# A change to a kernel

A Trainium2 kernel in raw Bass. Each change is traced through the code before it is run; then its result is given, and at the end why.

## The inputs

From the reference program:

~~~python
D_MODEL = 1024
BATCH = 1
SEQ = 256
DEPTH = 2
N_MIXERS = 2
N_MAMBA = (DEPTH + 1) // 2
N_MOBA = DEPTH // 2
SSM_EXPAND = 2
SSM_D_INNER = SSM_EXPAND * D_MODEL
SSM_HEAD_DIM = 64
SSM_HEADS = SSM_D_INNER // SSM_HEAD_DIM
SSM_GROUPS = 8
SSM_HEADS_PER_GROUP = SSM_HEADS // SSM_GROUPS
SSM_STATE = 128
SSM_CONV = 4
SSM_CHUNK = 256
SSM_CONV_DIM = SSM_D_INNER + 2 * SSM_GROUPS * SSM_STATE
SSM_IN_DIM = SSM_D_INNER + SSM_CONV_DIM + SSM_HEADS
ATTN_HEAD_DIM = 64
ATTN_HEADS = D_MODEL // ATTN_HEAD_DIM
MOBA_BLOCK = 256
MOBA_TOPK = 3
MOBA_Q_CHUNK = 16
ALIBI_MAX_BIAS = 8.0
D_FF = 2816
RMS_EPS = 1e-6
N_CONV_LAYERS = (DEPTH + N_MIXERS - 1) // N_MIXERS
N_NSA_LAYERS = DEPTH // N_MIXERS
CONV_WIDTH = 31
N_HEADS = 16
HEAD_DIM = 64
N_KV = 4
GROUP = N_HEADS // N_KV
ROT_DIM = HEAD_DIM // 4
ROPE_THETA = 500000.0
CMP_LEN = 32
CMP_STRIDE = 16
CMP_HIDDEN = 256
SEL_LEN = 64
SEL_TOPK = 16
WINDOW = 512
Q_BLOCK = 128
FFN_CONV_WIDTH = 3
EPS = 1e-6
PROJ_COLS = sum(PROJ_SIZES)
def setup_inputs(seed=0):
    out = dict(first_inputs(seed))
    for name, value in second_inputs(seed + 1).items():
        if name != "x":
            out[name + "_2"] = value
    return out
def setup_inputs(seed=0):
    import zlib
    import numpy as np
    out = dict(_drawn_inputs(seed))
    spreads = {}
    factors = {'ssm_conv_b': 6.036,
     'ssm_d': 4.882,
     'ssm_norm_w': 2.967,
     'conv_b_pw1_2': 3.838,
     'conv_ln_b_2': 4.021,
     'nsa_q_norm_2': 8.0,
     'nsa_kc_norm_2': 8.0,
     'nsa_ks_norm_2': 8.0,
     'nsa_kw_norm_2': 8.0,
     'nsa_pe_k_2': 8.0,
     'ffn_b_dw_2': 4.318}
    for name, (base, spread) in spreads.items():
        noise = np.random.default_rng([zlib.crc32(name.encode()), seed]).standard_normal(out[name].shape)
        drawn = base * np.exp(spread * noise) if base else spread * noise
        out[name] = __import__('jax').numpy.asarray(drawn.astype(out[name].dtype))
    for name, factor in factors.items():
        out[name] = (out[name] * factor).astype(out[name].dtype)
    return out
~~~

## The kernel

This version passes the check below. Parts that the changes do not touch are left out, as marked.

~~~python
from contextlib import ExitStack
import numpy as np
import concourse.bass as bass
from concourse import mybir
F32 = mybir.dt.float32
BF16 = mybir.dt.bfloat16
F32R = mybir.dt.float32r
ALU = mybir.AluOpType
ACT = mybir.ActivationFunctionType
AX_X = mybir.AxisListType.X
P = 128
L = 256
D = 1024
KD = D // P
# ... lines 15 to 17 left out
INNER = 2048
KI = INNER // P
SH = 32
GRP = 8
HPG = SH // GRP
AH = 16
HD = 64
NB = 3
NCMP = 15
EPS = 1e-6
TRI = L + P
SLOT = 2048
RING = 6
MRING = 3
GATE_SLOT = 8
MSLOTS = 12
NMOD = 6
MOD_ORDER = list(range(8)) + list(range(12, 24)) + list(range(8, 12)) + list(range(24, 72))
FOLD_AT = (2, 4, 7)
FSLOTS = 3 * PAIRS
LAYERS = [("ffn0", FSLOTS), ("ssm", 24 + 8), ("ffn1", FSLOTS), ("ffn2", FSLOTS), ("moba", 12 + 4),
          ("ffn3", FSLOTS), ("conf", 8 + 4), ("cffn0", FSLOTS), ("nsa", 10 + 4 + 4), ("cffn1", FSLOTS)]
AT_SLOT = {}
SLOTS = 0
for _name, _n in LAYERS:
    AT_SLOT[_name] = SLOTS
# ... lines 44 to 63 left out
def constants():
# ... lines 65 to 71 left out
    tri = [(s0 + i[:, None] <= t[None, :]).astype(np.float32) for s0 in (0, P)]
    put("tri", np.concatenate([tri[0], tri[1][:, P:]], 1))
    sq = np.concatenate([1 - tri[0], (1 - tri[1])[:, P:]], 1) * np.float32(-1e30)
# ... lines 75 to 101 left out
        self.eng, self.sem, self.n, self.off = eng, sem, 0, 0
    def link(self, ins, behind=0):
        ins.then_inc(self.sem, 1)
        self.n += 1
        self.eng.wait_ge(self.sem, self.n + self.off - behind)
def build(nc, x_in, c_in, vec_in, small_in, con_in, mod_in, w_in, out):
    with ExitStack() as ctx:
        def sb(name, shape, dt=F32):
            return ctx.enter_context(nc.sbuf_tensor(name, shape, dt))
        def sem(name):
            return ctx.enter_context(nc.semaphore(name))
        ring = sb("ring", [P, RING, SLOT])
        mring = sb("mring", [P, MRING, 2, D])
# ... lines 115 to 117 left out
        ones = sb("ones", [P, P])
# ... lines 119 to 122 left out
        H = sb("H", [P, KD, L])
        rstd = sb("rstd", [P, 2 * L])
# ... lines 125 to 130 left out
        ARENA = 24000
        arena_at = nc.sbuf_base
        arena = sb("arena", [P, ARENA])
        def part(at, *shape):
            n = int(np.prod(shape))
            assert at + n <= ARENA
            v = arena[:, at:at + n]
            if len(shape) == 2:
                return v.rearrange("p (a b) -> p a b", a=shape[0])
            if len(shape) == 3:
                return v.rearrange("p (a b c) -> p a b c", a=shape[0], b=shape[1])
            return v
        def rounded(name, at, *shape):
            assert at + int(np.prod(shape)) <= ARENA
            return nc.alloc_sbuf_tensor_at(name, [P, *shape], F32R, offset=arena_at + 4 * at)
        act_buf = part(0, 2, L)
        hid_hi = rounded("hid_hi", 2 * L, 4, L)
        hid_lo = rounded("hid_lo", 6 * L, 4, L)
        H_hi = rounded("H_hi", 10 * L, KD, L)
        H_lo = nc.alloc_sbuf_tensor_at("H_lo", [P, KD, L], F32R, offset=h_at)
        SPLIT_AT = [ARENA - 2 * SLOT * i for i in (1, 2, 3)]
        w_hi = [rounded(f"w_hi{i}", a, SLOT) for i, a in enumerate(SPLIT_AT)]
        w_lo = [rounded(f"w_lo{i}", a + SLOT, SLOT) for i, a in enumerate(SPLIT_AT)]
        Z = part(0, KI, L)
        XBC = part(KI * L, 2 * KI, L)
# ... lines 156 to 176 stand in the diff
        V = part(4096, 2, D)
        O = part(6144, KD, L)
        LAG = 3
        PBUF = LAG + 1
        def pairs_of(at, n):
            return part(at, n, 2, TRI)
        PT = pairs_of(8192, 2)
        nmax = part(8192 + 4 * TRI, PBUF, 2, 2)
        psum_ = part(8192 + 4 * TRI + 4 * PBUF, PBUF, 2, 2)
        HR = nc.alloc_sbuf_tensor_at("HR", [P, KD * L + 2 * L], F32, offset=h_at)
# ... lines 187 to 192 left out
        KS = part(10130, 2, L)
        KW = part(10642, 2, L)
        KC = part(11154, 2, L)
        VC = part(11666, 2, L)
# ... lines 197 to 217 left out
        taps = part(4864, TAPS, L)
        acc = ctx.enter_context(nc.psum_tensor("acc", [P, 4, 512], F32))
        up = ctx.enter_context(nc.psum_tensor("up", [P, 2, 512], F32))
        stat = ctx.enter_context(nc.psum_tensor("stat", [P, 512], F32))
# ... lines 222 to 229 stand in the diff
            return con[:, CON[name] + a:CON[name] + b]
        ident = cs("ident", 0, P)
        vec_landed, con_landed, small_landed, x_landed = (sem(s) for s in (
            "vec_landed", "con_landed", "small_landed", "x_landed"))
        slot_landed = [sem(f"slot_landed{i}") for i in range(RING)]
        mod_landed = [sem(f"mod_landed{i}") for i in range(MRING)]
        late_landed = [sem(f"late_landed{i}") for i in range(MRING)]
        slot_done = sem("slot_done")
        lead_ready = sem("lead_ready")
        sqz_used = sem("sqz_used")
# ... lines 240 to 242 left out
        mod_used = sem("mod_used")
# ... lines 244 to 250 left out
        sq_ready = sem("sq_ready")
# ... lines 252 to 257 left out
        pair_free = sem("pair_free")
# ... lines 259 to 268 left out
        misc_ready = sem("misc_ready")
        xt_ready = sem("xt_ready")
        misc_used = sem("misc_used")
        aux_v = sem("aux_v")
# ... lines 273 to 279 stand in the diff
        y_free = sem("y_free")
        score_ready = sem("score_ready")
        mask_done = sem("mask_done")
        max_ready = sem("max_ready")
# ... lines 284 to 324 left out
        def _(sp):
            sp.dma_start(cact[:, :], c_in).then_inc(c_landed, 16)
            sp.dma_start(vec[:, :], vec_in).then_inc(vec_landed, 16)
            def load_mod(n, m, wait):
                if wait is not None:
                    sp.wait_ge(mod_used, wait)
                sp.dma_start(mring[:, n % MRING, :, :], mod_in[m]).then_inc(mod_landed[n % MRING], 16)
# ... lines 332 to 334 left out
            sp.dma_start(con[:, :], con_in).then_inc(con_landed, 16)
            for n in range(MRING, GATE_SLOT):
                load_mod(n, n, n - MRING + 1)
            for j in range(RING):
                sp.dma_start(ring[:, j, :], w_in[j]).then_inc(slot_landed[j], 16)
            sp.dma_start(small[:, :], small_in).then_inc(small_landed, 16)
            with sp.Fori(1, SLOTS // RING) as it:
                for j in range(RING):
                    sp.wait_ge(slot_done, (it - 1) * RING + j + 1)
                    sp.dma_start(ring[:, j, :], w_in[it * RING + j]).then_inc(slot_landed[j], 16)
            sp.wait_ge(x_ready, XR["end"])
            sp.dma_start(out, X[:, :, :]).then_inc(out_stored, 16)
            sp.wait_ge(out_stored, 16)
        @block.gpsimd
        def _(pool):
            for n in range(GATE_SLOT, NMOD * MSLOTS):
                pool.wait_ge(mod_used, n - MRING + 1)
                pool.dma_start(mring[:, n % MRING, :, :], mod_in[MOD_ORDER[n]]).then_inc(late_landed[n % MRING], 16)
            def attention(units, base, Pb, out=None):
                def low(j):
                    pool.wait_ge(ohi_ready, base["o"] + j + 1)
                    pool.tensor_tensor(O_lo[:, j, :], O[:, j, :], O_hi[:, j, :].bitcast(F32), ALU.subtract).then_inc(h_ready, 1)
                units = list(units)
                per = len(units) // KD
                for u in range(len(units) + 1):
                    if u < len(units):
                        b = u % PBUF
                        pool.wait_ge(norm_ready, base["u"] + u + 1)
                        for tt, (c0, c1) in enumerate(((0, P), (P, TRI))):
                            ins = pool.tensor_tensor(Pb[b][:, :, c0:c1], Pb[b][:, :, c0:c1],
                                                     psum_[:, b, tt, :].unsqueeze(2).to_broadcast([P, 2, c1 - c0]),
                                                     ALU.mult)
                        ins.then_inc(p_ready, 1)
                    t = u - LAG - 3
                    if t >= 0 and (t + 1) % per == 0:
# ... lines 370 to 375 stand in the diff
                for tap in range(1, 31):
                    n = 30 * i + tap - 1
                    pool.wait_ge(tap_ready, 31 * i + tap + 1)
                    pool.tensor_tensor(CV[:, m, :], CV[:, m, :], taps[:, n % (TAPS - 1), :], ALU.add).then_inc(tap_added, 1)
# ... lines 380 to 382 left out
        def _(pe):
            state = dict(h=0, free=0, sq=0, misc=0, split=0, hid=0, rcp=0, presum=0, conv=0)
            mm = pe.matmul
            def landed(n, it=0):
                pe.wait_ge(slot_landed[n % RING], 16 * (n // RING + 1) + it * 16)
                return ring[:, n % RING, :]
            def sum_tiles(src, n, presum=True):
# ... lines 390 to 392 left out
                for m in range(n):
# ... lines 394 to 396 left out
                    if not presum or m:
                        pe.wait_ge(sq_ready, state["sq"])
# ... lines 399 to 482 left out
            def project_out(n0, src):
                for j in range(4):
                    w = landed(n0 + j)
                    for k in range(KD):
# ... lines 487 to 489 left out
                        for e in range(2):
                            ins = mm(acc[:, j, e * L:(e + 1) * L], w[:, k * L + e * P:k * L + (e + 1) * P],
                                     src[:, k, :], start=(k == 0 and e == 0), stop=(k == KD - 1),
                                     skip_group_check=True)
                    ins.then_inc(slot_done, 1)
            def misc_step(ins):
                ins.then_inc(misc_ready, 1)
                state["misc"] += 1
            def misc_wait():
                pe.wait_ge(misc_used, state["misc"])
            def ssm(n0):
                f0, s0 = state["free"], state["split"]
                pe.wait_ge(split_ready, s0 + 1)
                for k in range(KD):
                    state["h"] += 1
                    pe.wait_ge(h_ready, state["h"])
                    for tt in range(2):
                        dst, rows = misc[:, tt * SH:(tt + 1) * SH], slice(tt * P, (tt + 1) * P)
# ... lines 508 to 510 left out
                misc_step(ins)
                def pair_of(n, it=0):
                    pe.wait_ge(split_ready, s0 + n + 2 + it * RING)
                    if n >= 2:
                        pe.wait_ge(pair_free, f0 + n - 1 + it * RING)
                    for k in range(KD):
                        for e in range(2):
                            ins = three(up[:, n % 2, e * L:(e + 1) * L], buffer_of(n0, n % 2),
                                        slice(k * L + e * P, k * L + (e + 1) * P), H_hi_ssm[:, k, :], H_lo[:, k, :],
                                        start=(k == 0 and e == 0), stop=(k == KD - 1))
# ... lines 521 to 597 stand in the diff
                    for k in range(KI):
                        if m == 0:
                            state["h"] += 1
                            pe.wait_ge(h_ready, state["h"])
                        ins = three(acc_t(m), buffer_of(n0, 24 + m), slice(k * P, (k + 1) * P), Z_hi[:, k, :],
                                    Z_lo[:, k, :], start=(k == 0 and m % 2 == 0), stop=(k == KI - 1))
                    ins.then_inc(slot_done, 1)
                    if m == 0:
                        spread_root()
            def value_pairs(n0, count):
                for j in range(count):
                    pe.wait_ge(pair_free, state["free"] - 1)
                    w = landed(n0 + j)
                    for k in range(KD):
                        for tt in range(2):
                            ins = mm(up[:, state["free"] % 2, tt * L:(tt + 1) * L], H[:, k, tt * P:(tt + 1) * P],
                                     w[:, k * L:(k + 1) * L], start=(k == 0 and tt == 0), stop=(k == KD - 1),
                                     skip_group_check=True)
                    ins.then_inc(slot_done, 1)
                    state["free"] += 1
            def pairs(n0, count):
                for j in range(count):
                    if j >= 2:
                        pe.wait_ge(pair_free, state["free"] - 1)
                    pair(n0 + j, up[:, state["free"] % 2, :], H, first=(j == 0))
                    state["free"] += 1
            def attention(units, base, Pb, out=None):
# ... lines 625 to 627 left out
                for u in range(n + LAG + 1):
# ... lines 629 to 649 left out
                    if u >= LAG + 1:
# ... lines 651 to 655 left out
                        dst = [up[rows, a["tile"] % 2, 0:L] for e, rows in both]
# ... lines 657 to 702 left out
            def sum_tiles_plain(src):
                for i, m in enumerate(CONV_ORDER):
# ... lines 705 to 709 left out
                    ins = mm(stat[:, 0:L], ones[:, :], src[:, m, :], start=(i == 0), stop=(i == KD - 1),
                             skip_group_check=True)
# ... lines 712 to 857 left out
        def _(act):
            state = dict(x=0, h=0, xn=0, stat=0, free=0, hid=0, silu=0, dwc=0, misc=0, aux_v=0, mod=0)
            order = Chain(act, s_done)
            def root(width):
                state["stat"] += 1
                act.wait_ge(stat_ready, state["stat"])
                act.activation(rtok[:, :], stat[:, 0:2], ACT.Sqrt, scale=1.0 / width,
                               bias=eps[:, 0:1]).then_inc(root_ready, 1)
# ... lines 866 to 902 left out
            def ffn(n0, conv=False):
                high(n0, 2)
                def after(s, it):
# ... lines 906 to 918 left out
                    if f is not None:
                        act.wait_ge(pair_free, state["free"] + f + 1 + it * 4)
                        if f >= 2:
                            act.wait_ge(slot_done, n0 + 3 * (f // 2) - 1 + it * 6)
                        act.activation(hid_hi[:, f % 4, :], a, ACT.Copy).then_inc(hid_hi_ready, 1)
# ... lines 924 to 937 left out
            def ssm(n0):
                v, e, lnu, u = (soft[:, i].rearrange("p a h -> p (a h)") for i in range(4))
                f0, silu0 = state["free"], state["silu"]
                def lead(s):
                    act.wait_ge(slot_done, n0 + s + 1)
                    for t in range(2):
                        c = 2 * s + t
                        ins = act.activation(XBC[:, c, :], up[:, s % 2, t * L:(t + 1) * L], ACT.Identity,
                                             scale=v1("conv_w", 96 + c), bias=v1("conv_b", c))
                    ins.then_inc(lead_ready, 1)
                def silu(s):
                    act.wait_ge(pair_free, f0 + s + 1)
                    act.activation(XBC[:, 2 * s:2 * s + 2, :], XBC[:, 2 * s:2 * s + 2, :], ACT.Silu).then_inc(silu_ready, 1)
                aux_wait()
                act.activation(e, e, ACT.Exp).then_inc(aux_s, 1)
# ... lines 953 to 959 stand in the diff
                    else:
                        if s == 16:
                            silu(15)
                        act.wait_ge(slot_done, n0 + s + 1)
                        act.activation(Z[:, 2 * (s - 16):2 * (s - 16) + 2, :], up[:, s % 2, :].rearrange("p (a t) -> p a t", a=2),
                                       ACT.Silu).then_inc(pair_free, 1)
                    if s < 23:
# ... lines 967 to 988 stand in the diff
                for s in range(27, 32):
                    high(n0, s)
            def attention(units, base, Pb, out=None):
                n = len(list(units))
                per = n // KD
                def high_out(j):
                    act.wait_ge(o_taken, base["o"] + j + 1)
                    act.activation(O_hi[:, j, :], O[:, j, :], ACT.Copy).then_inc(ohi_ready, 1)
                for u in range(n + LAG):
                    if u >= LAG:
# ... lines 999 to 1002 left out
                        act.activation(PT[:, t % 2, :, :], acc[:, 2:4, 0:TRI], ACT.Copy).then_inc(pt_ready, 1)
                    if u < n:
                        act.wait_ge(max_ready, base["u"] + u + 1)
                        b = u % PBUF
                        for e in range(2):
                            for tt, (c0, c1) in enumerate(((0, P), (P, TRI))):
                                ins = act.activation(Pb[b][:, e, c0:c1], Pb[b][:, e, c0:c1], ACT.Exp,
                                                     bias=nmax[:, b, tt, e:e + 1], accum_out=psum_[:, b, tt, e:e + 1])
# ... lines 1011 to 1018 left out
            def evacuate(n, dst, scale=1.0):
                act.wait_ge(slot_done, n + 1)
                act.activation(dst, up[:, state["free"] % 2, :].rearrange("p (a t) -> p a t", a=2), ACT.Copy,
                               scale=scale).then_inc(pair_free, 1)
                state["free"] += 1
            def moba(n0):
                dst = [(Q[:, 2 * j:2 * j + 2, :], HD ** -0.5) for j in range(4)]
# ... lines 1026 to 1034 left out
            def conformer(n0):
                free0 = state["free"]
                todo = [(i, tap) for i in range(len(CONV_POOL)) for tap in range(31)]
                def products(count):
                    for i, tap in todo[:count]:
                        m, n = CONV_POOL[i], 30 * i + tap - 1
                        if tap == 0:
                            act.wait_ge(pair_free, free0 + m + 1)
                            act.activation(CV[:, m, :], UP[:, m, 0:L], ACT.Identity, scale=v1("w_dw", m),
                                           bias=v1("b_dw", m)).then_inc(tap_ready, 1)
# ... lines 1045 to 1050 left out
                for m in range(KD):
# ... lines 1052 to 1054 left out
                    act.activation(sgb[:, m % 2, :], up[:, state["free"] % 2, L:2 * L], ACT.Sigmoid,
                                   bias=v1("b_pw1", KD + m)).then_inc(silu_ready, 1)
# ... lines 1057 to 1066 left out
                for m in range(KD):
                    state["xn"] += 1
                    act.wait_ge(xn_ready, state["xn"])
                    act.activation(CV[:, m, :], CV[:, m, :], ACT.Silu, scale=v1("ln_g", m),
                                   bias=v1("ln_b", m)).then_inc(h_ready, 1)
                    state["h"] += 1
            def head_root(n):
                state["misc"] += 1
                act.wait_ge(misc_ready, state["misc"])
                act.activation(rstd[:, 0:n], misc[:, 0:n], ACT.Sqrt, scale=1.0 / HD,
                               bias=eps[:, 0:1]).then_inc(root_ready, 1)
            def nsa(n0):
# ... lines 1079 to 1082 left out
                dst = [Q[:, 2 * j:2 * j + 2, :] for j in range(4)] + [KS, KW, KC, VC]
                for j in range(8):
# ... lines 1085 to 1088 left out
                    if j == 6:
                        state["stat"] += 1
                        act.wait_ge(stat_ready, state["stat"])
                        act.activation(inv12, stat[:, 0:48], ACT.Sqrt, scale=1.0 / HD,
                                       bias=eps[:, 0:1]).then_inc(root_ready, 1)
# ... lines 1094 to 1154 left out
        def _(dve):
# ... lines 1156 to 1278 left out
            def ffn(n0, i=None, then=None, mod=None):
                low(n0, 2)
                links = 0 if i is None else 8
                def after(s, it):
                    f = hidden_tile(s)
                    if f is not None:
                        o, a = act_buf[:, f % 2, :], up[:, f % 2, 0:L]
                        if i is not None:
# ... lines 1287 to 1297 left out
                            dve.scalar_tensor_tensor(out=o[:, 2:L], in0=a[:, 0:L - 2], scalar=w[0], in1=o[:, 2:L],
                                                     op0=ALU.mult, op1=ALU.add).then_inc(dwc_ready, 1)
                        dve.wait_ge(silu_ready, state["silu"] + f + 1 + it * 4)
                        dve.tensor_tensor(o, o, up[:, f % 2, L:2 * L], ALU.mult).then_inc(pair_free, 1)
                    if s + 3 + 6 * (it if isinstance(it, int) else 0) < FSLOTS:
                        low(n0, s + 3, it)
                    if f is not None:
                        dve.wait_ge(hid_hi_ready, state["hid"] + f + 1 + it * 4)
                        dve.tensor_tensor(hid_lo[:, f % 4, :], o, hid_hi[:, f % 4, :].bitcast(F32),
                                          ALU.subtract).then_inc(hid_ready, 1)
# ... lines 1308 to 1327 left out
                update_ffn(n0, "gate" if i is None else "plain", then, square=i != 1)
            def misc_wait():
                state["misc"] += 1
                dve.wait_ge(misc_ready, state["misc"])
# ... lines 1332 to 1338 stand in the diff
                                       heads(v1("dt_bias", 0, SH)), ALU.add))
                dve.scalar_tensor_tensor(out=e, in0=v, scalar=-1.0, in1=v, op0=ALU.mult,
                                         op1=ALU.min).then_inc(aux_v, 1)
                dve.wait_ge(aux_s, 3)
                link(dve.tensor_scalar(u, e, 1.0, -1.0, ALU.add, ALU.add))
                link(dve.tensor_tensor(lnu, lnu, e, ALU.mult))
                link(dve.scalar_tensor_tensor(out=e, in0=u, scalar=0.0, in1=e, op0=ALU.is_equal, op1=ALU.mult))
                link(dve.tensor_scalar(u, u, 1e-30, None, ALU.max))
# ... lines 1347 to 1357 stand in the diff
                        for tap in range(1, 4):
                            for t in range(2):
                                c = 2 * s + t
                                o = XBC[:, c, tap:L]
                                ins = dve.scalar_tensor_tensor(out=o, in0=up[:, s % 2, t * L:(t + 1) * L - tap],
                                                               scalar=v1("conv_w", (3 - tap) * 32 + c), in1=o,
                                                               op0=ALU.mult, op1=ALU.add)
                                if tap == 3 and t == 1:
                                    ins.then_inc(pair_free, 1)
                                else:
                                    link(ins, behind=1)
                    else:
# ... lines 1370 to 1427 stand in the diff
                inverse_root()
                row = rstd[:, 0:L]
                link(dve.tensor_copy(row, stat[:, L:2 * L]))
                for m in range(KD):
                    if m % 2 == 0:
# ... lines 1433 to 1438 left out
                        dve.wait_ge(slot_done, n0 + 24 + m + 2)
# ... lines 1440 to 1507 left out
                    dve.scalar_tensor_tensor(out=UP[:, m, 30:30 + L], in0=up[:, state["free"] % 2, 0:L],
                                             scalar=v1("b_pw1", m), in1=sgb[:, m % 2, :], op0=ALU.add,
                                             op1=ALU.mult).then_inc(pair_free, 1)
# ... lines 1511 to 1716 left out
def kernel(x, c, norm_g, mod_w, mod_b, ffn_w_gate, ffn_w_up, ffn_w_down, ssm_w_in, ssm_conv_w, ssm_conv_b,
# ... lines 1718 to 1724 left out
    A = np.asarray
# ... lines 1726 to 1749 left out
    at = np.cumsum([0, 1024] + [256] * 6 + [48])
# ... lines 1751 to 1770 left out
    heads = [(j // 4 * 2 + half) * 4 + j % 4 for j in range(KD) for half in (0, 1)]
# ... lines 1772 to 1775 left out
        "ssm": wide(w_in[:, :, INNER:INNER + 4096]) + wide(w_in[:, :, :INNER]) + wide(ktiles(ssm_w_out[0]), P),
# ... lines 1777 to 1786 left out
    weights = np.stack([s for name, _ in LAYERS for s in stream[name]])
# ... lines 1788 to 1799 left out
~~~

## The check

Each version is built for the chip and then run in the instruction-level simulator with its race detector on. The run must end, and the outputs must be finite and agree with the reference within bounds. A version can fail by a data race, a semaphore race, a deadlock, NaN or inf, wrong values, a read of memory that it has not written, or a refusal by the build. The simulator fills memory that was never written with NaN and refuses most reads of bytes that still belong to an earlier tile. The race detector takes semaphore waits and drains, with what follows from them, as order. Queue order serves between TensorE's matmuls and transposes, except in the row-tile case below; on another engine it does not order a compute instruction's write after an earlier compute instruction's read, whatever the distance. It also counts as data races, when nothing orders them, two engines on one PSUM bank and 32-partition quadrant, reads included; two matmuls from different row tiles of one tiling mode into one bank and quadrant; and two Pool instructions in which different Q7 cores both read or both write the same 16 partitions, the cores being counted from each operand's start partition. A wait on an engine's compute instruction covers its earlier compute instructions. Most reads of SBUF or PSUM bytes last written under another tensor's name are refused, padding included.

## Change 1, to the kernel above

~~~diff
--- before.py
+++ after.py
@@ -156,21 +156,28 @@
         Z_lo = rounded("Z_lo", 0, KI, L)
         Z_hi = rounded("Z_hi", KI * L, KI, L)
         at = 3 * KI * L
-        tri_r = rounded("tri_r", at, TRI)
-        dta_hi = rounded("dta_hi", at + TRI, 2, SH)
-        dta_lo = rounded("dta_lo", at + TRI + 2 * SH, 2, SH)
-        dtT = part(at + TRI + 4 * SH, 4, SH)
-        acT = part(at + TRI + 8 * SH, 2, SH)
-        soft = part(at + TRI + 10 * SH, 4, 2, SH)
-        negA = part(at + TRI + 18 * SH, SH)
-        at += TRI + 19 * SH
+        cum_r = rounded("cum_r", at, TRI)
+        sel_r = rounded("sel_r", at + TRI, SH)
+        id_bf = nc.alloc_sbuf_tensor_at("id_bf", [P, P], BF16, offset=arena_at + 4 * (at + TRI + SH))
+        mask_bf = nc.alloc_sbuf_tensor_at("mask_bf", [P, P], BF16, offset=arena_at + 4 * (at + TRI + 3 * SH))
+        at += TRI + 5 * SH
+        dtT = part(at, 2, SH)
+        dta = part(at + 2 * SH, 2, 4 * SH)
+        nacT = part(at + 10 * SH, 2, SH)
+        soft = part(at + 12 * SH, 4, 2, SH)
+        negA = part(at + 20 * SH, SH)
+        at += 21 * SH
         H_hi_ssm = rounded("H_hi_ssm", at, KD, L)
         XT = part(at, 2, INNER)
         assert at + KD * L <= SPLIT_AT[1]
         dtw_hi = rounded("dtw_hi", 11200, KD, SH)
         dtw_lo = rounded("dtw_lo", 11456, KD, SH)
-        Wd = H.rearrange("p k t -> p (k t)")[:, 0:4 * TRI].rearrange("p (b t) -> p b t", b=4)
-        Yt = H.rearrange("p k t -> p (k t)")[:, 4 * TRI:4 * TRI + 2 * L].rearrange("p (b t) -> p b t", b=2)
+        WBUF = 3
+        Wd = part(at + 2 * INNER, WBUF, 2, TRI)
+        assert at + 2 * INNER + WBUF * 2 * TRI <= SPLIT_AT[0]
+        YBUF = 4
+        Yt = H[:, 0:YBUF, :]
+        sqz = H[:, YBUF:KD, :]
         Q = part(0, KD, L)
         K = part(2048, KD, L)
         QR = part(2048, KD, L)
@@ -222,8 +229,6 @@
         misc = ctx.enter_context(nc.psum_tensor("misc", [P, 512], F32))
         def acc_t(m):
             return acc[:, m // 2, (m % 2) * L:(m % 2 + 1) * L]
-        def sqz(m):
-            return rstd[:, (m % 2) * L:(m % 2 + 1) * L]
         def v1(name, col=0, n=1):
             return vec[:, VEC[name] + col:VEC[name] + col + n]
         def cs(name, a, b):
@@ -273,7 +278,11 @@
         aux_s = sem("aux_s")
         bc_ready = sem("bc_ready")
         cb_ready = sem("cb_ready")
-        seg_ready = sem("seg_ready")
+        sel_ready = sem("sel_ready")
+        cum_ready = sem("cum_ready")
+        xt_used = sem("xt_used")
+        zg_ready = sem("zg_ready")
+        sqz_ready = sem("sqz_ready")
         exp_ready = sem("exp_ready")
         w_ready = sem("w_ready")
         y_done = sem("y_done")
@@ -370,6 +379,20 @@
                         low(t // per)
                 for j in range((len(units) - LAG - 2) // per, KD):
                     low(j)
+            def ssm(n0):
+                pool.wait_ge(con_landed, 16)
+                pool.wait_ge(slot_done, n0)
+                pool.tensor_tensor(sel_r[:, :], ident[:, 0:SH], ident[:, SH:2 * SH], ALU.add)
+                pool.tensor_copy(id_bf[:, :], ident)
+                pool.tensor_copy(mask_bf[:, :], cs("mask_sq", 0, P)).then_inc(sel_ready, 1)
+                for m in range(KI):
+                    pool.wait_ge(y_free, m + 1)
+                    pool.tensor_tensor(Z[:, m, :], Z[:, m, :], Yt[:, m % YBUF, :], ALU.mult).then_inc(zg_ready, 1)
+                    pool.wait_ge(zg_ready, m + 1)
+                    if m >= KD - YBUF:
+                        pool.wait_ge(sqz_used, m - (KD - YBUF) + 1)
+                    pool.tensor_tensor(sqz[:, m % (KD - YBUF), :], Z[:, m, :], Z[:, m, :], ALU.mult).then_inc(sqz_ready, 1)
+            ssm(AT_SLOT["ssm"])
             attention(pairs_moba(), UNITS["moba"], Pb_moba)
             for i, m in enumerate(CONV_POOL):
                 pool.wait_ge(tap_ready, 31 * i + 1)
@@ -521,77 +544,81 @@
                     ins.then_inc(slot_done, 1)
                 for n in range(RING):
                     pair_of(n)
+                misc_wait()
+                tri0, tri1 = cs("tri", 0, L), cs("tri", L, TRI)
+                mm(misc[:, 0:SH], tri0[:, 0:P], dta[:, 0, 0:SH], start=True, stop=True, skip_group_check=True)
+                mm(misc[:, SH:2 * SH], tri0[:, P:L], dta[:, 0, 0:SH], start=True, stop=False, skip_group_check=True)
+                mm(misc[:, SH:2 * SH], tri1, dta[:, 1, 0:SH], start=False, stop=True, skip_group_check=True)
+                c0 = 2 * SH
+                mm(misc[:, c0:c0 + L], dta[:, 0, :], tri0, start=True, stop=False, skip_group_check=True)
+                mm(misc[:, c0 + P:c0 + L], dta[:, 1, :], tri1, start=False, stop=True, skip_group_check=True)
+                mm(misc[:, c0 + L:c0 + TRI], dta[:, 0, :], tri0[:, P:L], start=True, stop=False, skip_group_check=True)
+                misc_step(mm(misc[:, c0 + L:c0 + TRI], dta[:, 1, :], tri1, start=False, stop=True, skip_group_check=True))
                 with pe.Fori(0, 3) as it:
                     for n in range(RING, 2 * RING):
                         pair_of(n, it)
                 state["free"] += 24
                 state["split"] += 25
-                misc_wait()
-                tri0, tri1 = cs("tri", 0, L), cs("tri", L, TRI)
-                mm(misc[:, 0:SH], tri0[:, 0:P], dtT[:, 2, :], start=True, stop=True, skip_group_check=True)
-                mm(misc[:, SH:2 * SH], tri0[:, P:L], dtT[:, 2, :], start=True, stop=False, skip_group_check=True)
-                misc_step(mm(misc[:, SH:2 * SH], tri1, dtT[:, 3, :], start=False, stop=True,
-                             skip_group_check=True))
+                pe.wait_ge(sel_ready, 1)
+                pe.wait_ge(cum_ready, 1)
                 pe.wait_ge(pair_free, state["free"])
-                for j in range(8):
-                    if j >= 2:
-                        pe.wait_ge(pair_free, state["free"] - 1)
+                def transpose_x(n):
+                    if n >= 1:
+                        pe.wait_ge(xt_used, n)
                     for tt in range(2):
                         for e in range(2):
-                            ins = pe.transpose(up[:, j % 2, (2 * tt + e) * P:(2 * tt + e + 1) * P],
-                                               XBC[:, 2 * j + e, tt * P:(tt + 1) * P], ident)
+                            ins = pe.transpose(misc[:, (2 * tt + e) * P:(2 * tt + e + 1) * P],
+                                               XBC[:, 2 * n + e, tt * P:(tt + 1) * P], ident)
                     ins.then_inc(xt_ready, 1)
-                    state["free"] += 1
-                pe.wait_ge(pair_free, state["free"])
-                pe.wait_ge(aux_s, 4)
-                def y(h):
-                    pe.wait_ge(w_ready, h + 1)
-                    if h % 2 == 0 and h >= 4:
-                        pe.wait_ge(y_free, h // 2 - 1)
-                    dst = up[(h % 2) * HD:(h % 2 + 1) * HD, (h // 2) % 2, 0:L]
-                    mm(dst, XT[:, 0, h * HD:(h + 1) * HD], Wd[:, h % 4, 0:L], start=True, stop=False,
-                       skip_group_check=True)
-                    mm(dst[:, P:L], XT[:, 1, h * HD:(h + 1) * HD], Wd[:, h % 4, L:TRI], start=False, stop=True,
-                       skip_group_check=True).then_inc(y_done, 1)
-                for h in range(SH):
-                    g = h // HPG
-                    if h % HPG == 0:
-                        if g >= 2:
-                            pe.wait_ge(w_ready, HPG * (g - 1))
-                        Bg, Cg = XBC[:, KI + g, :], XBC[:, KI + GRP + g, :]
-                        mm(acc[:, 2 + g % 2, 0:L], Bg[:, 0:P], Cg, start=True, stop=True, skip_group_check=True)
-                        mm(acc[:, 2 + g % 2, L:TRI], Bg[:, P:L], Cg[:, P:L], start=False, stop=True,
-                           skip_group_check=True).then_inc(cb_ready, 1)
-                    if h >= 2:
-                        pe.wait_ge(seg_ready, h - 1)
-                    bc = acc[:, h % 2, :]
-                    mm(bc[:, 0:L], dta_hi[:, 0, h:h + 1].to_broadcast([P, P]), tri_r[:, 0:L], start=True, stop=False,
-                       skip_group_check=True)
-                    mm(bc[:, 0:L], dta_lo[:, 0, h:h + 1].to_broadcast([P, P]), tri_r[:, 0:L], start=False, stop=False,
-                       skip_group_check=True)
-                    mm(bc[:, P:L], dta_hi[:, 1, h:h + 1].to_broadcast([P, P]), tri_r[:, L:TRI], start=False,
-                       stop=False, skip_group_check=True)
-                    mm(bc[:, P:L], dta_lo[:, 1, h:h + 1].to_broadcast([P, P]), tri_r[:, L:TRI], start=False,
-                       stop=True, skip_group_check=True).then_inc(bc_ready, 1)
-                    if h >= 2:
-                        y(h - 2)
-                    if h >= 11 and h % 2:
-                        m = (h - 11) // 2
-                        state["sq"] += 1
-                        pe.wait_ge(sq_ready, state["sq"])
-                        for tt in range(2):
-                            ins = mm(stat[:, tt:tt + 1], sqz(m)[:, tt * P:(tt + 1) * P], ones[:, 0:1],
-                                     start=(m == 0 and tt == 0), stop=False, skip_group_check=True)
-                        ins.then_inc(sqz_used, 1)
-                y(SH - 2)
-                y(SH - 1)
-                for m in range((SH - 11 + 1) // 2, KI):
-                    state["sq"] += 1
-                    pe.wait_ge(sq_ready, state["sq"])
+                def y(j):
+                    pe.wait_ge(w_ready, j + 1)
+                    if j >= 2:
+                        pe.wait_ge(y_free, j - 1)
+                    dst = [up[e * HD:(e + 1) * HD, j % 2, 0:L] for e in range(2)]
+                    for e in range(2):
+                        h = 2 * j + e
+                        mm(dst[e], XT[:, 0, h * HD:(h + 1) * HD], Wd[:, j % WBUF, e, 0:L], start=True, stop=False,
+                           skip_group_check=True)
+                    for e in range(2):
+                        h = 2 * j + e
+                        ins = mm(dst[e][:, P:L], XT[:, 1, h * HD:(h + 1) * HD], Wd[:, j % WBUF, e, L:TRI], start=False,
+                                 stop=True, skip_group_check=True)
+                    ins.then_inc(y_done, 1)
+                SUM_LAG = 5
+                def square_sums(m):
+                    pe.wait_ge(sqz_ready, m + 1)
                     for tt in range(2):
-                        ins = mm(stat[:, tt:tt + 1], sqz(m)[:, tt * P:(tt + 1) * P], ones[:, 0:1], start=False,
-                                 stop=(m == KI - 1), skip_group_check=True)
+                        ins = mm(stat[:, tt:tt + 1], sqz[:, m % (KD - YBUF), tt * P:(tt + 1) * P], ones[:, 0:1],
+                                 start=(m == 0 and tt == 0), stop=(m == KI - 1), skip_group_check=True)
                     ins.then_inc(sqz_used if m < KI - 1 else stat_ready, 1)
+                for j in range(KI + 2):
+                    if j < KI:
+                        g = j // 2
+                        if j % 2 == 0:
+                            if g >= 2:
+                                pe.wait_ge(w_ready, 2 * (g - 1))
+                            Bg, Cg = XBC[:, KI + g, :], XBC[:, KI + GRP + g, :]
+                            mm(acc[:, 2 + g % 2, 0:L], Bg[:, 0:P], Cg, start=True, stop=True, skip_group_check=True)
+                            mm(acc[:, 2 + g % 2, L:TRI], Bg[:, P:L], Cg[:, P:L], start=False, stop=True,
+                               skip_group_check=True).then_inc(cb_ready, 1)
+                        for h in (2 * j, 2 * j + 1):
+                            if h >= 2:
+                                pe.wait_ge(exp_ready, h - 1)
+                            bc = acc[:, h % 2, 0:TRI]
+                            mm(bc, sel_r[:, h:h + 1].to_broadcast([P, P]), cum_r[:, :], start=True, stop=False,
+                               skip_group_check=True)
+                            for c in (0, L):
+                                ins = mm(bc[:, c:c + P], id_bf[:, :], mask_bf[:, :], start=False, stop=True,
+                                         skip_group_check=True)
+                            ins.then_inc(bc_ready, 1)
+                        if j % 2 == 0:
+                            transpose_x(j // 2)
+                    if j >= 2:
+                        y(j - 2)
+                    if j >= SUM_LAG:
+                        square_sums(j - SUM_LAG)
+                for m in range(KI + 2 - SUM_LAG, KI):
+                    square_sums(m)
                 for m in range(KD):
                     state["split"] += 1
                     pe.wait_ge(split_ready, state["split"])
@@ -953,7 +980,6 @@
                 act.activation(negA, v1("a_log", 0, SH), ACT.Exp).then_inc(aux_s, 1)
                 act.wait_ge(aux_s, 2)
                 act.activation(lnu, e, ACT.Ln, bias=ones[:, 0:1]).then_inc(aux_s, 1)
-                act.activation(tri_r[:, :], cs("tri", 0, TRI), ACT.Copy).then_inc(aux_s, 1)
                 for s in range(24):
                     if s < 16:
                         lead(s)
@@ -967,22 +993,29 @@
                         high(n0, s + 2)
                     if 1 <= s <= 15:
                         silu(s - 1)
-                state["free"] += 24 + 8
+                    if s == RING:
+                        act.wait_ge(misc_ready, 2)
+                        act.activation(cum_r[:, :], misc[:, 2 * SH:2 * SH + TRI], ACT.Copy).then_inc(aux_s, 1)
+                state["free"] += 24
                 state["silu"] += 16
-                def square(m):
-                    act.wait_ge(y_free, 0 + m + 1)
-                    if m >= 2:
-                        act.wait_ge(sqz_used, m - 1)
-                    act.activation(sqz(m), Z[:, m, :], ACT.Square).then_inc(sq_ready, 1)
+                def high_z(m):
+                    act.wait_ge(zg_ready, m + 1)
                     act.activation(Z_hi[:, m, :], Z[:, m, :], ACT.Copy, scale=v1("ssm_norm", m)).then_inc(zhi_ready, 1)
-                for h in range(SH):
-                    act.wait_ge(seg_ready, h + 1)
-                    act.activation(Wd[:, h % 4, :], Wd[:, h % 4, :], ACT.Exp).then_inc(exp_ready, 1)
-                    if h >= 6 and h % 2 == 0:
-                        square((h - 6) // 2)
-                for m in range(SH // 2 - 3, SH // 2):
-                    square(m)
-                act.wait_ge(y_done, SH)
+                act.wait_ge(cum_ready, 1)
+                for j in range(KI):
+                    if j >= WBUF:
+                        act.wait_ge(y_done, j - WBUF + 1)
+                    for e in range(2):
+                        h = 2 * j + e
+                        act.wait_ge(bc_ready, h + 1)
+                        act.activation(Wd[:, j % WBUF, e, 0:L], acc[:, h % 2, 0:L], ACT.Exp, bias=nacT[:, 0, h:h + 1])
+                        act.activation(Wd[:, j % WBUF, e, L:TRI], acc[:, h % 2, L:TRI], ACT.Exp,
+                                       bias=nacT[:, 1, h:h + 1]).then_inc(exp_ready, 1)
+                    if j >= 4:
+                        high_z(j - 4)
+                for m in range(KI - 4, KI):
+                    high_z(m)
+                act.wait_ge(y_done, KI)
                 high(n0, 25)
                 high(n0, 26)
                 root(INNER)
@@ -1332,7 +1365,7 @@
             def ssm(n0):
                 misc_wait()
                 v, e, lnu, u = (soft[:, i] for i in range(4))
-                dt, dta = dtT[:, 0:2, :], dtT[:, 2:4, :]
+                dt = dtT[:, :, :]
                 def heads(a):
                     return a.unsqueeze(1).to_broadcast([P, 2, SH])
                 link(dve.tensor_tensor(v, misc[:, 0:2 * SH].rearrange("p (a h) -> p a h", a=2),
@@ -1347,11 +1380,11 @@
                 link(dve.reciprocal(u, u))
                 link(dve.tensor_tensor(lnu, lnu, u, ALU.mult))
                 link(dve.tensor_tensor(lnu, lnu, e, ALU.add))
+                dt4 = dt.unsqueeze(2).to_broadcast([P, 2, 4, SH])
+                negA4 = negA.unsqueeze(1).unsqueeze(1).to_broadcast([P, 2, 4, SH])
                 link(dve.scalar_tensor_tensor(out=dt, in0=v, scalar=0.0, in1=lnu, op0=ALU.max, op1=ALU.add))
                 link(dve.tensor_scalar(negA, negA, -1.0, None, ALU.mult))
-                link(dve.tensor_tensor(dta, dt, heads(negA), ALU.mult))
-                link(dve.tensor_copy(dta_hi[:, :, :], dta))
-                dve.tensor_tensor(dta_lo[:, :, :], dta, dta_hi[:, :, :].bitcast(F32), ALU.subtract).then_inc(misc_used, 1)
+                dve.tensor_tensor(dta.rearrange("p a (r h) -> p a r h", r=4), dt4, negA4, ALU.mult).then_inc(misc_used, 1)
                 for s in range(24):
                     if s < 16:
                         dve.wait_ge(lead_ready, s + 1)
@@ -1370,58 +1403,50 @@
                         fold(2, s - 16)
                     if s + 2 <= 24:
                         low(n0, s + 2)
+                    if s == RING:
+                        misc_wait()
+                        dve.wait_ge(aux_s, 4)
+                        dve.tensor_scalar(nacT.rearrange("p a h -> p (a h)"), misc[:, 0:2 * SH], -1.0, None, ALU.mult)
+                        dve.tensor_tensor(cum_r[SH:2 * SH, :], misc[SH:2 * SH, 2 * SH:2 * SH + TRI],
+                                          cum_r[SH:2 * SH, :].bitcast(F32), ALU.subtract).then_inc(cum_ready, 1)
                 state["free"] += 24
                 state["silu"] += 16
-                misc_wait()
-                dve.tensor_copy(acT.rearrange("p a h -> p (a h)"), misc[:, 0:2 * SH]).then_inc(misc_used, 1)
-                dve.wait_ge(misc_used, 2)
-                dve.wait_ge(aux_s, 4)
                 state["aux_s"] += 1
-                for j in range(8):
-                    dve.wait_ge(xt_ready, j + 1)
+                def weights(j):
+                    dve.wait_ge(exp_ready, 2 * j + 2)
+                    if j % 2 == 0:
+                        dve.wait_ge(cb_ready, j // 2 + 1)
+                    cb = acc[:, 2 + (j // 2) % 2, 0:TRI].unsqueeze(1).to_broadcast([P, 2, TRI])
+                    dve.tensor_tensor(Wd[:, j % WBUF, :, :], Wd[:, j % WBUF, :, :], cb, ALU.mult).then_inc(w_ready, 1)
+                def scale_x(n):
+                    dve.wait_ge(xt_ready, n + 1)
                     dve.tensor_tensor(
-                        XT[:, :, j * L:(j + 1) * L].rearrange("p a (h c) -> p a h c", c=HD),
-                        up[:, j % 2, :].rearrange("p (a h c) -> p a h c", a=2, c=HD),
-                        dtT[:, 0:2, 4 * j:4 * j + 4].unsqueeze(3).to_broadcast([P, 2, 4, HD]),
-                        ALU.mult).then_inc(pair_free, 1)
-                state["free"] += 8
-                def weight(h):
-                    dve.wait_ge(exp_ready, h + 1)
-                    if h % HPG == 0:
-                        dve.wait_ge(cb_ready, h // HPG + 1)
-                    dve.tensor_tensor(Wd[:, h % 4, :], Wd[:, h % 4, :], acc[:, 2 + (h // HPG) % 2, 0:TRI],
-                                      ALU.mult).then_inc(w_ready, 1)
-                def gated(m):
-                    dve.wait_ge(y_done, 2 * m + 2)
-                    link(dve.scalar_tensor_tensor(out=Yt[:, m % 2, :], in0=XBC[:, m, :], scalar=v1("ssm_d", m),
-                                                  in1=up[:, m % 2, 0:L], op0=ALU.mult, op1=ALU.add))
-                    dve.tensor_tensor(Z[:, m, :], Z[:, m, :], Yt[:, m % 2, :], ALU.mult).then_inc(y_free, 1)
+                        XT[:, :, n * L:(n + 1) * L].rearrange("p a (h c) -> p a h c", c=HD),
+                        misc[:, :].rearrange("p (a h c) -> p a h c", a=2, c=HD),
+                        dtT[:, 0:2, 4 * n:4 * n + 4].unsqueeze(3).to_broadcast([P, 2, 4, HD]),
+                        ALU.mult).then_inc(xt_used, 1)
+                def skip(m):
+                    dve.wait_ge(y_done, m + 1)
+                    if m >= YBUF:
+                        dve.wait_ge(zg_ready, m - YBUF + 1)
+                    dve.scalar_tensor_tensor(out=Yt[:, m % YBUF, :], in0=XBC[:, m, :], scalar=v1("ssm_d", m),
+                                             in1=up[:, m % 2, 0:L], op0=ALU.mult, op1=ALU.add).then_inc(y_free, 1)
                 def low_z(m):
                     dve.wait_ge(zhi_ready, m + 1)
                     dve.scalar_tensor_tensor(out=Z_lo[:, m, :], in0=Z[:, m, :], scalar=v1("ssm_norm", m),
                                              in1=Z_hi[:, m, :].bitcast(F32), op0=ALU.mult,
                                              op1=ALU.subtract).then_inc(h_ready, 1)
-                for h in range(SH):
-                    dve.wait_ge(bc_ready, h + 1)
-                    if h >= 4:
-                        dve.wait_ge(y_done, h - 3)
-                    dve.scalar_tensor_tensor(out=Wd[:, h % 4, 0:L], in0=acc[:, h % 2, 0:L], scalar=acT[:, 0, h:h + 1],
-                                             in1=cs("mask_sq", 0, L), op0=ALU.subtract, op1=ALU.add)
-                    dve.scalar_tensor_tensor(out=Wd[:, h % 4, L:TRI], in0=acc[:, h % 2, P:L],
-                                             scalar=acT[:, 1, h:h + 1], in1=cs("mask_sq", L, TRI), op0=ALU.subtract,
-                                             op1=ALU.add).then_inc(seg_ready, 1)
-                    if h >= 1:
-                        weight(h - 1)
-                    if h >= 5 and h % 2:
-                        gated((h - 5) // 2)
-                    if h >= 9 and h % 2:
-                        low_z((h - 9) // 2)
-                weight(SH - 1)
-                for m in (KI - 2, KI - 1):
-                    gated(m)
-                    low_z(m - 2)
-                low_z(KI - 2)
-                low_z(KI - 1)
+                for j in range(KI + 2):
+                    if j < KI:
+                        if j % 2 == 0:
+                            scale_x(j // 2)
+                        weights(j)
+                    if j >= 2:
+                        skip(j - 2)
+                    if j >= 5:
+                        low_z(j - 5)
+                for m in range(KI - 3, KI):
+                    low_z(m)
                 state["sq"] += KI
                 low(n0, 25)
                 low(n0, 26)
~~~

### Trace

1. The diff, in order:
- Layout: `tri_r`, `dta_hi/lo`, `acT` go. `cum_r`, `sel_r`, `id_bf`, `mask_bf`, a fourfold `dta`, `nacT`, a 3-deep paired `Wd` (now in the arena), and `Yt`, `sqz` in `H` arrive.
- The `sqz` helper over `rstd` goes.
- Semaphores: `seg_ready` goes; `sel_ready`, `cum_ready`, `xt_used`, `zg_ready`, `sqz_ready` arrive.
- Pool gains `ssm`: constants, gating multiply, squares.
- PE: cumulative sums after the first six pairs, transposes through `misc`, masked broadcasts in `acc` 0/1, paired `y`, `square_sums`.
- ACT: `cum_r` copy, Exp straight from PSUM with `nacT` bias, `high_z`; its Square goes.
- DVE: `nacT`, residual rows, paired `weights`, `scale_x`, `skip`, `low_z`.

2. Space. `at` = 12288; `cum_r` to 12672, `sel_r` to 12704, `id_bf` (256 B = 64 words) to 12768, `mask_bf` to 12832. `dtT` to 12896, `dta` to 13152, `nacT` to 13216, `soft` to 13472, `negA` to 13504. `H_hi_ssm` ends at 15552, below `SPLIT_AT[1]` = 15808. `XT` ends at 17600 and `Wd` at 17600 + 2304 = 19904 = `SPLIT_AT[0]`. Both asserts hold, the second exactly.

3. Do `XT` and `Wd` collide with split buffer 1 (15808 to 19904)? Pair 23 is its last reader before the heads; ACT waits for `slot_done, n0 + s + 1` with s = 23, and DVE's first `scale_x` waits for a transpose issued after all pairs. Refilling by `high(n0, 25)` follows `act.wait_ge(y_done, KI)`, and DVE's `low` follows `skip(15)`, which waits for `y_done` 16. Closed.

4. Sums in `misc`. Columns: 64 + 384 = 448 of 512. The groups are issued one after another, each finished before the next `start=True`, so the Trainium skill's PSUM page rule that `first_mm` clears bits but not data does no harm. `dta` holds four copies of 32 heads, so rows 0-31 and 32-63 both hold the sums. ACT rounds everything into `cum_r`, then DVE after `aux_s` 4 overwrites rows 32-63 with the residual. `sel_r[p, h]` is 1 at p = h and p = 32 + h, so the broadcast is high plus low. `nacT` supplies minus the cumulative value at s. The mask block applies at columns 0 and 256, the two diagonal blocks. The arithmetic agrees with the old formula.

5. Semaphore `misc_used`. The old code incremented it twice in `ssm` (`dve.wait_ge(misc_used, 2)`); the new one increments once, while PE still runs `misc_step` twice. A later PE `misc_wait()` would ask for a count one too high. Within the printed part only one call occurs, satisfied by 1. Later callers and increments lie in left-out lines, so this stays open rather than proved.

6. Head loop, PSUM. Broadcast for h = 2 waits for `exp_ready` 1, so bank 0 has been read. At j = 4, g = 2 waits for `w_ready` 2, so bank 2 has been read by `weights(0)` and `weights(1)`. `y(2)` waits for `y_free` 1, so `up` bank 0 has been read by `skip(0)`. The two halves of `dst` lie in different quadrants, so their `start=True` clears are separate. `transpose_x(1)` waits for `xt_used` 1. No collision.

7. Can the loop hang? At PE j = 5: Exp(5) needs `y_done` 3, from `y(2)` at PE j = 4. `y(3)` needs `w_ready` 4 and `y_free` 2, both from earlier DVE trips. `square_sums(0)` needs `sqz_ready` 1, which needs `y_free` 1. At the end `square_sums(15)` needs Pool's m = 15, which waits for `sqz_used` 12, supplied by m = 11. No cycle.

8. `Yt` and `sqz` rings. `skip(4)` waits for `zg_ready` 1, so `Yt` slot 0 has been read. Pool's square m = 4 waits for `sqz_used` 1. `Z_hi[:, m, :]` lies over `XBC[:, m, :]`; `high_z(m)` waits for `zg_ready` m + 1, which follows `y_free` m + 1, after `skip(m)` read it; the transposes precede that `y`. Closed.

9. `Z_lo` starts at arena word 0, as does `Z`, so `low_z(m)` overwrites the bytes of `Z[:, m, :]`. After Pool's gating multiply, their readers are ACT's copy, `low_z` itself, and now Pool's `pool.tensor_tensor(sqz[...], Z[:, m, :], Z[:, m, :], ALU.mult)`. Is that Pool read finished before `low_z(m)` writes?
- `low_z(m)` waits for `zhi_ready` m + 1. ACT's `high_z(m)` waits for `zg_ready` m + 1, given by Pool's multiply m. The square m comes after that multiply and signals only `sqz_ready`.
- Formerly the Square and the `Z_hi` copy both sat on ACT, so `zhi_ready` covered both.

10. Is there an indirect order? Middle trip m = 5, at DVE j = 10. `skip(8)` waits for `zg_ready` 5, covering multiply 4, and for `y_done` 9. PE issues `y(8)` in its trip 10 before `square_sums(5)`; the last sum before it is `square_sums(4)`, which covers square 4 only. `weights(10)` waits for Exp(10), which depends on broadcasts issued at the start of PE trip 10, again after `square_sums(4)`. `y(8)` waits for `y_free` 7, DVE's own work. Nothing covers square 5.
First trip m = 0, DVE j = 5: `skip(3)` has no `zg_ready` wait and `y(3)` precedes `square_sums(0)`. Square 0 is uncovered.
Last m = 15: `low_z(15)` waits for `zhi_ready` 16, from `zg_ready` 16, Pool's last multiply. No later `zg_ready` exists, and `stat_ready` is reached by DVE only in `inverse_root()` afterwards. Square 15 is uncovered whatever semaphore values happen to be seen.

11. Could timing serve as order? The Trainium skill's overview states that engines run in parallel and synchronize only through semaphores. At the tail, after `zg_ready` 16, Pool squares 256 two-input columns while ACT copies the same tile and DVE then overwrites it: a close contest, and the checker takes waits, not distance, as order.

12. Weighing. The unordered Pool read against DVE's `Z_lo` write occurs for every m from 0 to 15 on every schedule, inside the SSM layer. The `misc_used` shortfall of step 5 could stall a later layer, but only on lines not printed, and it would be met after the SSM loop. The forecast is a data race on the `Z` / `Z_lo` bytes.

Verdict before the run: it fails with a data race (chance of passing: 5 in 100).

### Result

The version deadlocked.

~~~text
DeadlockException: Deadlock detected!
simulate(): machine quiescent with 18 timeline(s) still parked — deadlock:
  core 0 I-10138: parked on SemWait { wait: SyncWait { sync_type: semaphore, id: 149, ant_name: Some("xt_ready"), wait_mode: sem_ge_imm, wait_value: Some(1), wait_reg: None }, receive_overhead_ns: 7 }
  core 0 I-12686: parked on SemWait { wait: SyncWait { sync_type: semaphore, id: 116, ant_name: Some("slot_done"), wait_mode: sem_ge_reg, wait_value: None, wait_reg: Some("SP_tmp_138") }, receive_overhead_ns: 0 }
  core 0 I-1908: parked on SemWait { wait: SyncWait { sync_type: semaphore, id: 155, ant_name: Some("sel_ready"), wait_mode: sem_ge_imm, wait_value: Some(1), wait_reg: None }, receive_overhead_ns: 12 }
  core 0 I-230: parked on SemWait { wait: SyncWait { sync_type: semaphore, id: 122, ant_name: Some("mod_used"), wait_mode: sem_ge_imm, wait_value: Some(33), wait_reg: None }, receive_overhead_ns: 8 }
  core 0 I-7836: parked on SemWait { wait: SyncWait { sync_type: semaphore, id: 153, ant_name: Some("bc_ready"), wait_mode: sem_ge_imm, wait_value: Some(1), wait_reg: None }, receive_overhead_ns: 8 }
[cut]
~~~

## Trying a fix

The cut message shows Pool parked on `mod_used` 33, PE on `sel_ready` 1, DVE on `xt_ready` 1, ACT on `bc_ready` 1. Pool's loop asks for `n - MRING + 1`, so it stands at n = 35. `MOD_ORDER` positions 24 to 31 feed `fold(2, s - 16)`, likely bringing the count to 32; the next uses follow the heads. Placing Pool's `ssm` after all loads closed the circle. A repair can issue loads 8 to 34, run `ssm`, then load the rest. Three slips behind it are mended too: the race of steps 9 and 10, cured by `high_z` waiting for `sqz_ready`; the missing second `misc_used` of step 5; and DVE's stale `state["sq"] += KI`, which likely mirrors a `sq_ready` no longer incremented here.

~~~diff
--- before.py
+++ after.py
@@ -357,7 +357,10 @@
         @block.gpsimd
         def _(pool):
-            for n in range(GATE_SLOT, NMOD * MSLOTS):
-                pool.wait_ge(mod_used, n - MRING + 1)
-                pool.dma_start(mring[:, n % MRING, :, :], mod_in[MOD_ORDER[n]]).then_inc(late_landed[n % MRING], 16)
+            def load_late(first, last):
+                for n in range(first, last):
+                    pool.wait_ge(mod_used, n - MRING + 1)
+                    pool.dma_start(mring[:, n % MRING, :, :], mod_in[MOD_ORDER[n]]).then_inc(late_landed[n % MRING], 16)
+            before_heads = 2 * MSLOTS + GATE_SLOT + MRING
+            load_late(GATE_SLOT, before_heads)
             def attention(units, base, Pb, out=None):
                 def low(j):
@@ -394,4 +397,5 @@
                     pool.tensor_tensor(sqz[:, m % (KD - YBUF), :], Z[:, m, :], Z[:, m, :], ALU.mult).then_inc(sqz_ready, 1)
             ssm(AT_SLOT["ssm"])
+            load_late(before_heads, NMOD * MSLOTS)
             attention(pairs_moba(), UNITS["moba"], Pb_moba)
             for i, m in enumerate(CONV_POOL):
@@ -1000,5 +1004,5 @@
                 state["silu"] += 16
                 def high_z(m):
-                    act.wait_ge(zg_ready, m + 1)
+                    act.wait_ge(sqz_ready, m + 1)
                     act.activation(Z_hi[:, m, :], Z[:, m, :], ACT.Copy, scale=v1("ssm_norm", m)).then_inc(zhi_ready, 1)
                 act.wait_ge(cum_ready, 1)
@@ -1407,5 +1411,6 @@
                         misc_wait()
                         dve.wait_ge(aux_s, 4)
-                        dve.tensor_scalar(nacT.rearrange("p a h -> p (a h)"), misc[:, 0:2 * SH], -1.0, None, ALU.mult)
+                        dve.tensor_scalar(nacT.rearrange("p a h -> p (a h)"), misc[:, 0:2 * SH], -1.0, None,
+                                          ALU.mult).then_inc(misc_used, 1)
                         dve.tensor_tensor(cum_r[SH:2 * SH, :], misc[SH:2 * SH, 2 * SH:2 * SH + TRI],
                                           cum_r[SH:2 * SH, :].bitcast(F32), ALU.subtract).then_inc(cum_ready, 1)
@@ -1448,5 +1453,4 @@
                 for m in range(KI - 3, KI):
                     low_z(m)
-                state["sq"] += KI
                 low(n0, 25)
                 low(n0, 26)
~~~

Load 34 needs `mod_used` 32, which the last fold before the heads supplies, so Pool reaches `sel_ready`; load 35 then waits after Pool's squares. `sqz_ready` m + 1 covers both Pool reads before `Z_lo` is written, and square 15 needs only `sqz_used` 12, so the tail still drains. `misc_used` again reaches 2, matching PE. The main risk is the `sq` count, whose users are left out, and any fault in the long part never reached. Chance of passing: 77 in 100.

The patched version passed the check.

The pass bears out the split of the loads; the patched version was not run on a chip. No run tested alone the `sqz_ready`, `misc_used` and `sq` hunks; the last two guess at left-out lines, as does the place of the next `mod_used`. The fault is cured. Loads from n = 35 now wait behind Pool's squares, and ACT's copy behind each square; a `sqz_ready` wait in `low_z` would spare the copy.

## Why change 1 failed

The rule comes from the code and the Trainium skill's PSUM page: the GpSimdE queue is strict FIFO, so a wait placed before an instruction on Pool holds that instruction too. A chip would hang too: the cycle is made of ordinary semaphore waits on an in-order queue. In the kernel before the change the same loop stood first on Pool, but no engine needed Pool compute before the MoBA attention.

The trace in hindsight. Step 7 went wrong. Its "No cycle." covered only the head loop and assumed that Pool had already entered `ssm`. No step visited Pool's earlier work. That loop runs to n = 71 and needs `mod_used` 69, while `fold(2, s - 16)` shows the third of six modulations still being used up inside the SSM layer.

Steps 9 and 10 hold on a recount: no printed wait covers square m before `low_z(m)` writes. The deadlock came first, so no run reported that race, and the patched version orders the pair. Step 12 erred in ranking it first.

Step 5's shortfall, one `misc_used` increment against two `misc_step` calls, is counted correctly. The patched version restores the second increment, so whether a later layer would have stalled on it was never run.

To carry over. When a change gives an engine new work in the middle of a kernel, read that engine's whole program from its start. Check that every wait placed before the new work can be met without the work's own result.
